# A change to a kernel

A Trainium2 kernel in raw Bass. Each change is traced through the code before it is run; then its result is given, and at the end why.

## The inputs

From the reference program:

~~~python
D_MODEL = 1024
BATCH = 1
SEQ = 256
DEPTH = 1
RET_HEADS = 4
RET_QK_DIM = 64
RET_V_DIM = 128
RET_CHUNK = 128
RET_WIDTH = RET_HEADS * RET_V_DIM
MOBA_HEADS = 8
MOBA_HEAD_DIM = 64
MOBA_WIDTH = MOBA_HEADS * MOBA_HEAD_DIM
MOBA_BLOCK = 256
MOBA_TOPK = 3
MOBA_QBLOCK = 64
REL_BUCKETS = 32
REL_MAX_DIST = 128
D_FF = -(-8 * D_MODEL // (3 * 256)) * 256
MIX_WIDTH = RET_WIDTH + MOBA_WIDTH
IN_COLS = 2 * RET_HEADS * RET_QK_DIM + 2 * RET_WIDTH + 3 * MOBA_WIDTH
EPS = 1e-6
ROPE_BASE = 10000.0
kernel_name = "hybrid_retention_moba_sandwich_block"
_drawn_inputs = setup_inputs
def setup_inputs(seed: int = 0) -> dict:
    key = jax.random.key(seed)
    ks = jax.random.split(key, 12)
    f32 = jnp.float32
    def w(k, shape, fan_in):
        return jax.random.normal(k, shape, f32) * fan_in ** -0.5
    def gain(k):
        return 1.0 + 0.02 * jax.random.normal(k, (DEPTH, D_MODEL), f32)
    return {
        "x": jax.random.normal(ks[0], (BATCH, SEQ, D_MODEL), f32),
        "w_in": w(ks[1], (DEPTH, D_MODEL, IN_COLS), D_MODEL),
        "w_out": w(ks[2], (DEPTH, MIX_WIDTH, D_MODEL), MIX_WIDTH),
        "pre_mix_norm": gain(ks[3]),
        "post_mix_norm": gain(ks[4]),
        "pre_ffn_norm": gain(ks[5]),
        "post_ffn_norm": gain(ks[6]),
        "rel_bias": 0.5 * jax.random.normal(ks[7], (REL_BUCKETS, MOBA_HEADS), f32),
        "w_gate": w(ks[8], (DEPTH, D_MODEL, D_FF), D_MODEL),
        "w_up": w(ks[9], (DEPTH, D_MODEL, D_FF), D_MODEL),
        "w_down": w(ks[10], (DEPTH, D_FF, D_MODEL), D_FF),
    }
def setup_inputs(seed=0):
    import zlib
    import numpy as np
    out = dict(_drawn_inputs(seed))
    spreads = {}
    factors = {'post_mix_norm': 3.484, 'pre_ffn_norm': 3.235, 'post_ffn_norm': 4.753}
    for name, (base, spread) in spreads.items():
        noise = np.random.default_rng([zlib.crc32(name.encode()), seed]).standard_normal(out[name].shape)
        drawn = base * np.exp(spread * noise) if base else spread * noise
        out[name] = __import__('jax').numpy.asarray(drawn.astype(out[name].dtype))
    for name, factor in factors.items():
        out[name] = (out[name] * factor).astype(out[name].dtype)
    return out
~~~

## The kernel

This version passes the check below. Parts that the changes do not touch are left out, as marked.

~~~python
import math
from contextlib import ExitStack
import numpy as np
import concourse.bass as bass
from concourse import mybir
F32 = mybir.dt.float32
F32R = mybir.dt.float32r
BF16 = mybir.dt.bfloat16
ALU = mybir.AluOpType
ACT = mybir.ActivationFunctionType
AX_X = mybir.AxisListType.X
P = 128
D = 1024
S = 256
NT = S // P
NK = D // P
RH, RD, RV = 4, 64, 128
MH, MD = 8, 64
MB = MH * MD // P
IN_COLS = 2 * RH * RD + 2 * RH * RV + 3 * MH * MD
DFF = -(-8 * D // (3 * 256)) * 256
EPS = 1e-6
BUCKETS, MAX_DIST = 32, 128
CW = 512
UNIT = 1024
RQK_COL, RV_COL, RG_COL, MQ_COL, MK_COL, MV_COL = range(6)
ORDER = [MQ_COL, MK_COL, MV_COL, RQK_COL, RV_COL, RG_COL]
NG = IN_COLS // CW
UPG = NK * CW // UNIT
KPU = UNIT // CW
N_IN = NG * UPG
WOUT_K = [4, 5, 6, 7, 0, 1, 2, 3]
N_OUT = len(WOUT_K)
FG = 256
NF = DFF // FG
GU = NK * 2 * FG // UNIT
DN = FG * D // (P * UNIT)
PER = GU + DN
RAW = 6
RING = 8
DRING = 4
HALVED = 4
WARM = 10
LEAD = 5
LO_UNITS = {16: [], 17: [21], 18: [22], 19: [23, 24]}
MASKED = 1e30
REV = 2 * P + S // 2
Q_T, K_T, S0, RQK_T = 6, 9, 10, 18
PT_LAG, PV_LAG = 2, 3
RS_SLOT = {19: [0], 20: [1, 2], 21: [3]}
RS_BANK = [0, 0, 1, 0]
RPV_SLOT = {21: [0, 1], 22: [2, 3]}
MIX_T = 22
def backwards(ap):
    *outer, (step, n) = [list(d) for d in ap.ap]
    return bass.AP(ap.tensor, ap.offset + (n - 1) * step, [*outer, [-step, n]])
def hybrid_layer(nc, xt, x, g_post_mix, g_pre_ffn, g_post_ffn, rel_bias,
                 w_in, w_out, w_gu, w_dn, ident_c, rope_c, decay_c, bucket_c, bias_row, out):
    with ExitStack() as ctx:
        def sb(name, shape, dt=F32, scope=ctx):
            return scope.enter_context(nc.sbuf_tensor(name, shape, dt))
        def sem(name):
            return ctx.enter_context(nc.semaphore(name))
        raw = sb("raw", [P, RAW, UNIT])
        w_hi = sb("w_hi", [P, RING, UNIT], F32R)
        w_lo = sb("w_lo", [P, RING, UNIT], F32R)
        a_hi = sb("a_hi", [P, NK, S], F32R)
        a_lo = sb("a_lo", [P, NK, S], F32R)
        m_hi = sb("m_hi", [P, NK, S], F32R)
        m_lo = sb("m_lo", [P, NK, S], F32R)
        xs = sb("xs", [P, NT, D])
        xg = sb("xg", [P, NT, D])
        gm = sb("gm", [P, D])
        gp = sb("gp", [P, D])
        gf = sb("gf", [P, D])
        junk = sb("junk", [P, CW])
        ident = sb("ident", [P, P])
        ms = sb("ms", [P, 4, NT, 2])
        va = sb("va", [P, 4, NT])
        rstd = sb("rstd", [P, 4, NT])
        nq = sb("nq", [P, NT])
        half = sb("half", [P, RH])
        warm = sb("warm", [P, RH])
        X_, MIX_, X1_, F_ = range(4)
        RET_ = 4
        FACTORS = [(what, t) for what in (X_, RET_, MIX_, X1_, F_) for t in range(NT)]
        with ExitStack() as attn:
            v = sb("v", [P, NT, CW], scope=attn)
            rv = sb("rv", [P, NT, CW], scope=attn)
            decay = sb("decay", [P, RH, 3 * P], scope=attn)
            rope = sb("rope", [P, NT, 3, RD // 2], scope=attn)
            lmin = sb("lmin", [P, NT, MH], scope=attn)
            esum = sb("esum", [P, NT, MH], scope=attn)
            erec = sb("erec", [P, NT, MH], scope=attn)
            rms4 = sb("rms4", [P, NT, RH], scope=attn)
            rs4 = sb("rs4", [P, NT, RH], scope=attn)
            with ExitStack() as early:
                qn = sb("qn", [P, NT, CW], scope=early)
                kn = sb("kn", [P, NT, CW], scope=early)
                xT = sb("xT", [P, NK + NK * S], scope=early)
                rel = sb("rel", [BUCKETS + 1, MH], scope=early)
                bucket = sb("bucket", [BUCKETS + 1, REV], scope=early)
                brow = sb("brow", [MH, REV], scope=early)
            with ExitStack() as late:
                rot = sb("rot", [P, NT, CW], scope=late)
                rot_b = sb("rot_b", [P, CW], scope=late)
                rT = sb("rT", [P, 4, S], scope=late)
                rs = sb("rs", [P, RH, 3 * P], scope=late)
                with ExitStack() as mid:
                    bias = sb("bias", [P, MH, S], scope=mid)
                    qT = sb("qT", [P, MB, S], scope=mid)
                    kT = sb("kT", [P, MB, S], scope=mid)
                    pr = sb("pr", [P, 3, 3 * P], scope=mid)
                    pT = sb("pT", [P, 2, 3 * P], scope=mid)
                with ExitStack() as tail:
                    ret = sb("ret", [P, NT, CW], scope=tail)
                    gate = sb("gate", [P, NT, CW], scope=tail)
                    mix = sb("mix", [P, NT, D], scope=tail)
        with ExitStack() as ffn:
            d_hi = sb("d_hi", [P, DRING, UNIT], F32R, scope=ffn)
            d_lo = sb("d_lo", [P, DRING, UNIT], F32R, scope=ffn)
            h_hi = sb("h_hi", [P, NT, DN, P], F32R, scope=ffn)
            h_lo = sb("h_lo", [P, NT, DN, P], F32R, scope=ffn)
            sil = sb("sil", [P, NT, FG], scope=ffn)
            hid = sb("hid", [P, NT, FG], scope=ffn)
            res = sb("res", [P, NT, D], scope=ffn)
        bank01 = ctx.enter_context(nc.psum_tensor("bank01", [P, 2, CW], F32))
        bank23 = ctx.enter_context(nc.psum_tensor("bank23", [P, 2, CW], F32))
        bank45 = ctx.enter_context(nc.psum_tensor("bank45", [P, 2, CW], F32))
        bank67 = ctx.enter_context(nc.psum_tensor("bank67", [P, 2, CW], F32))
        pj = [bank01, bank23]
        wk = bank45
        po = bank67
        ro = bank01
        pm = [bank67, bank23]
        ph = bank45
        pg = bank01
        pt = bank45
        pf = [bank67, bank23]
        raw_half = [sem(f"raw_half{i}") for i in range(HALVED)]
        raw_loaded = [sem(f"raw_loaded{i}") for i in range(RAW)]
# ... lines 142 to 153 left out
        gp_loaded = sem("gp_loaded")
        gf_loaded = sem("gf_loaded")
        ident_loaded = sem("ident_loaded")
        rope_loaded = sem("rope_loaded")
# ... lines 158 to 168 left out
        var_ready = sem("var_ready")
        half_ready = sem("half_ready")
        rstd_ready = sem("rstd_ready")
# ... lines 172 to 175 left out
        v_nat = sem("v_nat")
        rv_nat = sem("rv_nat")
        rot_ready = sem("rot_ready")
        gate_ready = sem("gate_ready")
        q_turned = sem("q_turned")
        k_turned = sem("k_turned")
        r_turned = sem("r_turned")
        qT_ready = sem("qT_ready")
        kT_ready = sem("kT_ready")
        rT_ready = sem("rT_ready")
        s_done = sem("s_done")
        l_ready = sem("l_ready")
        p_ready = sem("p_ready")
        pt_done = sem("pt_done")
        pT_ready = sem("pT_ready")
        pv_done = sem("pv_done")
        rs_done = sem("rs_done")
        rs_ready = sem("rs_ready")
        ro_done = sem("ro_done")
# ... lines 195 to 200 left out
        wm_done = sem("wm_done")
        xg_ready = sem("xg_ready")
        hg_ready = sem("hg_ready")
        hg_turned = sem("hg_turned")
# ... lines 205 to 208 left out
        x1_ready = sem("x1_ready")
        gu_done = sem("gu_done")
        sil_ready = [sem(f"sil_ready{t}") for t in range(NT)]
        hid_ready = [sem(f"hid_ready{t}") for t in range(NT)]
# ... lines 213 to 220 left out
        def gu_n(g, s):
            return N_IN + N_OUT + GU + PER * (g - 1) + s
        def dn_n(g, j):
            if isinstance(g, int) and g == NF - 1:
                return N_IN + N_OUT + GU + PER * g + j
            return N_IN + N_OUT + GU + PER * g + GU + j
        assert PER == RAW
        def gain(k):
            return xT[:, k:k + 1]
        def x_block(k):
            return xT[:, NK + k * S:NK + (k + 1) * S]
        def wait_x_block(eng, k):
            if k == 0:
                eng.wait_ge(xt_first, 16)
            elif k == 1 or k % KPU == 0:
                eng.wait_ge(xt_loaded[k // KPU], 16)
        def wait_raw(eng, n, rounds=0):
            eng.wait_ge(raw_loaded[n % RAW], 16 * rounds + 16 * (n // RAW + 1))
        def wait_factor(eng, what, t):
            eng.wait_ge(rstd_ready, FACTORS.index((what, t)) + 1)
        def wait_projection(eng, group, t):
            if t == 0:
                eng.wait_ge(proj_done, group + 1)
            else:
                eng.wait_ge(w_used, UPG * (group + 1))
        def wait_mixer(eng, t, c):
            if (t, c) == (1, 1):
                eng.wait_ge(w_used, N_IN + N_OUT)
            else:
                eng.wait_ge(wm_done, 2 * t + c + 1)
        def wait_gate_up(eng, g, t):
            if t == 0:
                eng.wait_ge(gu_done, g + 1)
            else:
                eng.wait_ge(w_used, GU * g + (N_IN + N_OUT + GU))
        def wait_down(eng, g, t):
            if t == 0:
                eng.wait_ge(dn_done, g + 1)
            else:
                eng.wait_ge(d_used, DN * g + DN)
        block = ctx.enter_context(nc.Block())
        @block.sync
        def _(sp):
            def load(n, slot, src):
                if not (isinstance(n, int) and n < RAW):
                    sp.wait_ge(lo_ready, n - RAW + 1)
                sp.dma_start(raw[:, slot, :], src).then_inc(raw_loaded[slot], 16)
            def load_x(k0, k1, done):
                a, b = (NK + k0 * S if k0 else 0), NK + k1 * S
                sp.dma_start(xT[:, a:b], xt[:, a:b]).then_inc(done, 16)
            for n in range(N_IN):
                if 5 <= n < 5 + NT:
                    sp.dma_start(xs[:, n - 5, :], x[(n - 5) * P:(n - 4) * P, :]).then_inc(x_loaded[n - 5], 16)
                if n == 6:
                    sp.dma_start(ident[:, :], ident_c).then_inc(ident_loaded, 16)
                if n < HALVED:
                    for i in range(KPU):
                        sp.dma_start(raw[:, n, i * CW:(i + 1) * CW], w_in[n][:, i * CW:(i + 1) * CW]
                                     ).then_inc(raw_half[n] if i == 0 else raw_loaded[n], 16)
                        if n == 0:
# ... lines 281 to 287 left out
                    load(n, n % RAW, w_in[n])
                if n == 12:
                    sp.dma_start(rope[:, :, :, :], rope_c).then_inc(rope_loaded, 16)
                if n == 15:
                    sp.dma_start(decay[:, :, :], decay_c).then_inc(decay_loaded, 16)
                if n == 16:
                    sp.dma_start(gp[:, :], g_pre_ffn.broadcast_to([P, D])).then_inc(gp_loaded, 16)
                if n == 18:
                    sp.dma_start(gm[:, :], g_post_mix.broadcast_to([P, D])).then_inc(gm_loaded, 16)
                if n == 20:
                    sp.dma_start(gf[:, :], g_post_ffn.broadcast_to([P, D])).then_inc(gf_loaded, 16)
            for i in range(N_OUT):
                load(N_IN + i, (N_IN + i) % RAW, w_out[i])
            base = N_IN + N_OUT
            for s in range(GU):
                load(base + s, (base + s) % RAW, w_gu[s])
            def group(g, n0):
                for s in range(GU):
                    load(gu_n(g, s), (n0 + s) % RAW, w_gu[GU * g + s])
                for j in range(DN):
                    load(dn_n(g - 1, j), (n0 + GU + j) % RAW, w_dn[DN * (g - 1) + j])
            group(1, gu_n(1, 0))
            group(2, gu_n(2, 0))
            with sp.Fori(3, NF - 1, 2) as g:
                group(g, gu_n(3, 0))
                group(g + 1, gu_n(4, 0))
            for j in range(DN):
                load(dn_n(NF - 1, j), dn_n(NF - 1, j) % RAW, w_dn[DN * (NF - 1) + j])
            for t in range(NT):
                for c in range(2):
                    sp.wait_ge(res_ready, 2 * t + c + 1)
                    sp.dma_start(out[t * P:(t + 1) * P, c * CW:(c + 1) * CW],
                                 res[:, t, c * CW:(c + 1) * CW]).then_inc(out_stored, 16)
            sp.wait_ge(out_stored, 16 * 2 * NT)
        @block.gpsimd
        def _(pool):
            def factor(i):
                what, t = FACTORS[i]
                src = rms4[:, t, :] if what == RET_ else va[:, what, t:t + 1]
                dst = rs4[:, t, :] if what == RET_ else rstd[:, what, t:t + 1]
                pool.wait_ge(var_ready, i + 1)
                pool.tensor_tensor(dst, src, half[:, 0:src.shape[1]], ALU.pow).then_inc(rstd_ready, 1)
            pool.memset(rel[BUCKETS:BUCKETS + 1, :], 1.0).then_inc(rel_one, 1)
            pool.wait_ge(rel_one, 1)
            pool.memset(half[:, :], -0.5).then_inc(half_ready, 1)
            pool.wait_ge(half_ready, 1)
            pool.dma_start(rel[0:BUCKETS, :], rel_bias).then_inc(rel_loaded, 16)
            pool.dma_start(bucket[:, :], bucket_c).then_inc(rel_loaded, 16)
            pool.wait_ge(brow_ready, 1)
            pool.dma_start(bias_row, brow[:, :]).then_inc(brow_stored, 16)
            for i in range(NT):
                factor(i)
            pool.wait_ge(brow_stored, 16)
            pool.wait_ge(x_lo, NK)
            pool.dma_start(bias[:, :, :], bass.AP(bias_row.tensor, 0, [[1, P], [REV, MH], [1, S]])
                           ).then_inc(bias_loaded, 16)
            pool.wait_ge(gp_loaded, 16)
            pool.wait_ge(gm_loaded, 16)
            for t in range(NT):
                pool.wait_ge(x_loaded[t], 16)
                pool.tensor_tensor(xg[:, t, :], xs[:, t, :], gp[:, :], ALU.mult).then_inc(xg_ready, 1)
            pool.wait_ge(xg_ready, NT)
            pool.tensor_tensor(gp[:, :], gm[:, :], gp[:, :], ALU.mult).then_inc(xg_ready, 1)
            for what in (RET_, MIX_):
                for t in range(NT):
                    factor(FACTORS.index((what, t)))
            for t in range(NT):
                for c in range(2):
                    cols = slice(c * CW, (c + 1) * CW)
                    pool.wait_ge(mixn_ready, 2 * t + c + 1)
                    pool.tensor_tensor(xs[:, t, cols], xs[:, t, cols], mix[:, t, cols], ALU.add
                                       ).then_inc(x1_ready, 1)
                factor(FACTORS.index((X1_, t)))
# ... lines 361 to 363 left out
        def _(act):
            def hi_in(n):
                wait_raw(act, n)
                if n >= RING:
                    act.wait_ge(w_used, n - RING + 1)
                act.activation(w_hi[:, n % RING, :], raw[:, n % RAW, :], ACT.Copy).then_inc(hi_ready, 1)
            squared = [0]
            def squares(what, t, c, src):
                if squared[0]:
                    act.wait_ge(sq_done, squared[0])
                squared[0] += 1
                act.activation(junk[:, 0:CW], src, ACT.Square, scale=1.0 / math.sqrt(D),
                               accum_out=ms[:, what, t, c:c + 1]).then_inc(sq_done, 1)
            act.wait_ge(half_ready, 1)
            act.activation(warm[:, :], half[:, :], ACT.Copy).then_inc(warmed, 1)
            for i in range(NK // KPU):
                for k in range(KPU * i, KPU * (i + 1)):
                    if i < HALVED:
                        cols = slice(k % KPU * CW, (k % KPU + 1) * CW)
                        if k % KPU == 0:
                            act.wait_ge(raw_half[i], 16)
                        else:
                            wait_raw(act, i)
                        act.activation(w_hi[:, i, cols], raw[:, i, cols], ACT.Copy
                                       ).then_inc(hi_half if k % KPU == 0 else hi_ready, 1)
                    wait_x_block(act, k)
                    act.activation(a_hi[:, k, :], x_block(k), ACT.Copy, scale=gain(k)).then_inc(x_hi, 1)
                if i >= HALVED:
                    hi_in(i)
            hi_in(4)
            def rows_out(dst, group, scale, done):
                for t in range(NT):
                    wait_projection(act, group, t)
                    act.activation(dst[:, t, :], pj[group % 2][:, t, :], ACT.Copy,
                                   scale=scale(t)).then_inc(done, 1)
            def turned_out(dst, src, turned, done, order=lambda ap: ap):
                for t in range(NT):
                    act.wait_ge(turned, t + 1)
                    act.activation(dst[:, :, t * P:(t + 1) * P],
                                   order(src[:, t, :].rearrange("p (b i) -> p b i", i=P)), ACT.Copy
                                   ).then_inc(done, 1)
            def r_x(t):
                return rstd[:, X_, t:t + 1]
            for u in range(N_IN):
                if 0 <= u - (S0 + 1) < MH:
                    h = u - (S0 + 1)
                    act.wait_ge(l_ready, h + 1)
                    for t, (a, b) in enumerate([(0, P), (P, 3 * P)]):
                        act.activation(pr[:, h % 3, a:b], pr[:, h % 3, a:b], ACT.Exp,
                                       bias=lmin[:, t, h:h + 1], scale=-1.0,
                                       accum_out=esum[:, t, h:h + 1]).then_inc(p_ready, 1)
                if u == Q_T + 1:
                    turned_out(qT, wk, q_turned, qT_ready, order=backwards)
                if u == K_T + 1:
                    turned_out(kT, wk, k_turned, kT_ready)
                hi_in(u + LEAD)
                if u == 0:
                    act.wait_ge(brow_done, 1)
                    act.activation(brow[:, :], wk[0:MH, 0, 0:REV], ACT.Copy).then_inc(brow_ready, 1)
                if u < NT:
                    act.wait_ge(w_used, 1)
                    act.wait_ge(x_loaded[u], 16)
                    for c in range(2):
                        squares(X_, u, c, xs[:, u, c * CW:(c + 1) * CW])
                if u == UPG:
                    act.wait_ge(nq_ready, 1)
                    wait_factor(act, X_, NT - 1)
                    rows_out(qn, 0, lambda t: nq[:, t:t + 1], q_nat)
                if u == 2 * UPG:
                    rows_out(kn, 1, r_x, k_nat)
                if u == 3 * UPG:
                    rows_out(v, 2, r_x, v_nat)
                if u == RQK_T + 1:
                    turned_out(rT, bank23, r_turned, rT_ready)
                if u == 5 * UPG:
                    rows_out(rv, 4, r_x, rv_nat)
                if u == MIX_T + 1:
                    for t, b in ((0, 1), (1, 0)):
                        act.wait_ge(mix_turned, t + 1)
                        act.activation(m_hi[:, 4:8, t * P:(t + 1) * P],
                                       backwards(wk[:, b, :].rearrange("p (b i) -> p b i", i=P)), ACT.Copy
                                       ).then_inc(mhi_ready, 1)
                    act.wait_ge(ro_done, RH)
                    for t in range(NT):
                        act.activation(ret[:, t, :], ro[:, t, :], ACT.Square, scale=1.0 / math.sqrt(RV)
# ... lines 449 to 454 left out
            for t, b in ((0, 1), (1, 0)):
                act.wait_ge(mix_turned, NT + t + 1)
                act.activation(m_hi[:, 0:4, t * P:(t + 1) * P],
                               wk[:, b, :].rearrange("p (b i) -> p b i", i=P), ACT.Copy
                               ).then_inc(mhi_ready, 1)
            for s in range(GU):
                hi_in(N_IN + N_OUT + s)
            def mixer_squares(t, c):
                wait_mixer(act, t, c)
                squares(MIX_, t, c, pm[t][:, c, :])
            def a_hi_part(t, c):
                act.wait_ge(hg_turned, 2 * t + c + 1)
                act.activation(a_hi[:, 4 * c:4 * c + 4, t * P:(t + 1) * P],
                               ph[:, c, :].rearrange("p (b i) -> p b i", i=P), ACT.Copy
                               ).then_inc(ahi_ready, 1)
            def x1_squares(t):
                for c in range(2):
                    act.wait_ge(x1_ready, 2 * t + c + 1)
                    squares(X1_, t, c, xs[:, t, c * CW:(c + 1) * CW])
# ... lines 474 to 479 left out
            def hi_gu(g, s, g0):
                n0 = gu_n(g0, s)
                wait_raw(act, n0, g - g0)
                a0 = N_IN + N_OUT + GU * g0 + s
                act.wait_ge(w_used, N_IN + N_OUT + GU * g + s - RING + 1)
                act.activation(w_hi[:, a0 % RING, :], raw[:, n0 % RAW, :], ACT.Copy).then_inc(hi_ready, 1)
            def hi_dn(g, j, g0):
                n0 = dn_n(g0, j)
                wait_raw(act, n0, g - g0)
                if not (isinstance(g, int) and DN * g + j < DRING):
                    act.wait_ge(d_used, DN * g + j - DRING + 1)
                act.activation(d_hi[:, (DN * g0 + j) % DRING, :], raw[:, n0 % RAW, :], ACT.Copy
                               ).then_inc(hi_ready, 1)
            def silu(g, t):
                wait_gate_up(act, g, t)
                if not (isinstance(g, int) and g == 0):
                    act.wait_ge(hid_ready[t], g)
                act.activation(sil[:, t, :], pg[:, t, 0:FG], ACT.Silu, scale=rstd[:, X1_, t:t + 1]
                               ).then_inc(sil_ready[t], 1)
            def h_hi_part(g, t):
                act.wait_ge(h_turned[t], g + 1)
                if not (isinstance(g, int) and g == 0):
                    wait_down(act, g - 1, t)
                act.activation(h_hi[:, t, :, :], pt[:, t, 0:FG].rearrange("p (b i) -> p b i", i=P),
                               ACT.Copy).then_inc(hhi_ready[t], 1)
            def group(g, g0, more=True):
                if more:
                    for s in range(GU - 1):
                        hi_gu(g + 1, s, g0 + 1)
                silu(g, 0)
                h_hi_part(g - 1, 1)
                if more:
                    hi_gu(g + 1, GU - 1, g0 + 1)
                for j in range(DN):
                    hi_dn(g, j, g0)
                silu(g, 1)
                h_hi_part(g, 0)
# ... lines 517 to 542 left out
        def _(dve):
            steps = [0]
            def small(ins):
                steps[0] += 1
                ins.then_inc(stat, 1)
                dve.wait_ge(stat, steps[0])
            def lo_in(n):
                dve.wait_ge(hi_ready, n + 1)
                dve.tensor_tensor(w_lo[:, n % RING, :], raw[:, n % RAW, :],
                                  w_hi[:, n % RING, :].bitcast(F32), ALU.subtract).then_inc(lo_ready, 1)
            def factor(what, t, squared):
                dve.wait_ge(sq_done, squared)
                dve.tensor_scalar(va[:, what, t:t + 1], ms[:, what, t, 0:1], ms[:, what, t, 1:2], EPS,
                                  ALU.add, ALU.add).then_inc(var_ready, 1)
            dve.memset(junk[:, 0:CW // 2], 0.0).then_inc(zeros_ready, 1)
            for i in range(NK // KPU):
                for k in range(KPU * i, KPU * (i + 1)):
# ... lines 560 to 572 left out
            def rotary(t):
# ... lines 574 to 578 left out
                def table(i, n):
                    return rope[:, t, i:i + 1, :].broadcast_to([P, n, half])
# ... lines 581 to 585 left out
                small(dve.scalar_tensor_tensor(out=turned[:, :, 1, :], in0=halves[:, :, 0, :], scalar=r,
                                               in1=table(1, 2 * RH), op0=ALU.mult, op1=ALU.mult))
                dve.tensor_tensor(rot[:, t, :], rot[:, t, :], rot_b[:, :], ALU.add).then_inc(rot_ready, 1)
                dve.wait_ge(rot_ready, t + 1)
            def logits(h):
                dve.wait_ge(s_done, h + 1)
                if h >= 3:
                    dve.wait_ge(pt_done, h - 2)
                for t, (a, b) in enumerate([(0, P), (P, 3 * P)]):
                    ins = dve.tensor_tensor_reduce(out=pr[:, h % 3, a:b], in0=wk[:, 0, a:b],
                                                   in1=bias[:, h, P - t * P:S], scale=1.0,
                                                   scalar=3.0e38, op0=ALU.add, op1=ALU.min,
                                                   accum_out=lmin[:, t, h:h + 1])
                ins.then_inc(l_ready, 1)
            for u in range(N_IN):
# ... lines 601 to 604 left out
                if 0 <= u - (S0 + PT_LAG + 1) < MH:
                    h = u - (S0 + PT_LAG + 1)
                    dve.wait_ge(pt_done, h + 1)
                    if h >= 2:
                        dve.wait_ge(pv_done, h - 1)
                    dve.tensor_copy(pT[:, h % 2, :], wk[:, 1, 0:3 * P]).then_inc(pT_ready, 1)
                if u == 4 * UPG:
                    dve.wait_ge(rope_loaded, 16)
# ... lines 613 to 624 left out
                for h in RS_SLOT.get(u - 1, []):
                    if h == 0:
                        dve.wait_ge(decay_loaded, 16)
                    dve.wait_ge(rs_done, h + 1)
                    dve.tensor_tensor(rs[:, h, :], wk[:, RS_BANK[h], 0:3 * P], decay[:, h, :], ALU.mult
                                      ).then_inc(rs_ready, 1)
                if u == S0 + PV_LAG + MH:
                    dve.wait_ge(p_ready, NT * MH)
                    small(dve.reciprocal(erec[:, :, :], esum[:, :, :]))
                    dve.wait_ge(pv_done, MH)
                    for t in range(NT):
                        dve.tensor_tensor(mix[:, t, CW:D].rearrange("p (h e) -> p h e", e=MD),
# ... lines 637 to 676 left out
            def scaled(t):
                if t == 0:
                    dve.wait_ge(xg_ready, NT + 1)
                for c in range(2):
                    cols = slice(c * CW, (c + 1) * CW)
# ... lines 682 to 698 left out
            def a_lo_part(t, c):
                dve.wait_ge(ahi_ready, 2 * t + c + 1)
                dve.tensor_tensor(a_lo[:, 4 * c:4 * c + 4, t * P:(t + 1) * P],
                                  ph[:, c, :].rearrange("p (b i) -> p b i", i=P),
                                  a_hi[:, 4 * c:4 * c + 4, t * P:(t + 1) * P].bitcast(F32), ALU.subtract
                                  ).then_inc(alo_ready, 1)
            def residual(t):
                for c in range(2):
                    cols = slice(c * CW, (c + 1) * CW)
                    dve.scalar_tensor_tensor(out=mix[:, t, cols], in0=pm[t][:, c, :],
                                             scalar=rstd[:, MIX_, t:t + 1], in1=gm[:, cols],
                                             op0=ALU.mult, op1=ALU.mult).then_inc(mixn_ready, 1)
# ... lines 711 to 713 left out
            def lo_gu(g, s, g0):
                n0 = gu_n(g0, s)
                slot = (N_IN + N_OUT + GU * g0 + s) % RING
                dve.wait_ge(hi_ready, gu_n(g, s) + 1)
                dve.tensor_tensor(w_lo[:, slot, :], raw[:, n0 % RAW, :], w_hi[:, slot, :].bitcast(F32),
                                  ALU.subtract).then_inc(lo_ready, 1)
            def lo_dn(g, j, g0):
                n0 = dn_n(g0, j)
                slot = (DN * g0 + j) % DRING
                dve.wait_ge(hi_ready, dn_n(g, j) + 1)
                dve.tensor_tensor(d_lo[:, slot, :], raw[:, n0 % RAW, :], d_hi[:, slot, :].bitcast(F32),
                                  ALU.subtract).then_inc(lo_ready, 1)
            def hidden(g, t):
                dve.wait_ge(sil_ready[t], g + 1)
                if not (isinstance(g, int) and g == 0):
                    dve.wait_ge(h_turned[t], g)
                dve.scalar_tensor_tensor(out=hid[:, t, :], in0=pg[:, t, FG:2 * FG],
                                         scalar=rstd[:, X1_, t:t + 1], in1=sil[:, t, :],
                                         op0=ALU.mult, op1=ALU.mult).then_inc(hid_ready[t], 1)
            def h_lo_part(g, t):
                dve.wait_ge(hhi_ready[t], g + 1)
                dve.tensor_tensor(h_lo[:, t, :, :], pt[:, t, 0:FG].rearrange("p (b i) -> p b i", i=P),
                                  h_hi[:, t, :, :].bitcast(F32), ALU.subtract).then_inc(hlo_ready[t], 1)
            def group(g, g0, more=True):
                if more:
                    for s in range(GU - 1):
                        lo_gu(g + 1, s, g0 + 1)
                hidden(g, 0)
                h_lo_part(g - 1, 1)
                if more:
                    lo_gu(g + 1, GU - 1, g0 + 1)
                for j in range(DN):
                    lo_dn(g, j, g0)
                hidden(g, 1)
                h_lo_part(g, 0)
# ... lines 749 to 768 left out
            h_lo_part(NF - 1, 1)
            dve.wait_ge(gf_loaded, 16)
            for t in range(NT):
                for c in range(2):
# ... lines 773 to 775 left out
                    else:
                        factor(F_, t, 14 + 2 * t)
                    dve.tensor_tensor(res[:, t, cols], pf[t][:, c, :], gf[:, cols], ALU.mult
                                      ).then_inc(res_part, 1)
                wait_factor(dve, F_, t)
                dve.wait_ge(res_part, 2 * t + 2)
                for c in range(2):
                    cols = slice(c * CW, (c + 1) * CW)
                    dve.scalar_tensor_tensor(out=res[:, t, cols], in0=res[:, t, cols],
                                             scalar=rstd[:, F_, t:t + 1], in1=xs[:, t, cols],
                                             op0=ALU.mult, op1=ALU.add).then_inc(res_ready, 1)
        @block.tensor
        def _(pe):
            def product(acc, hi, lo, wh, wl, first, last):
                pe.matmul(acc, hi, wh, start=first, stop=False)
                pe.matmul(acc, hi, wl, start=False, stop=False)
                return pe.matmul(acc, lo, wh, start=False, stop=last)
            def tile(t):
                return slice(t * P, (t + 1) * P)
            def turn(dst, src, blocks, done):
                for b in range(blocks):
                    ins = pe.transpose(dst[:, b * P:(b + 1) * P], src[:, b * P:(b + 1) * P], ident[:, :])
                ins.then_inc(done, 1)
            zeros = junk[:, 0:CW // 2].bitcast(BF16)
            pe.wait_ge(zeros_ready, 1)
            for _ in range(WARM):
                pe.matmul(bank67[:, 0, :], zeros[:, 0:P], zeros[:, 0:CW], start=True, stop=True)
            def first_unit(u):
                for i in range(KPU):
                    k, cols = KPU * u + i, slice(i * CW, (i + 1) * CW)
                    pe.wait_ge(hi_half if i == 0 else hi_ready, u + 1)
                    pe.wait_ge(x_hi, k + 1)
                    for t in range(NT):
                        pe.matmul(pj[0][:, t, :], a_hi[:, k, tile(t)], w_hi[:, u, cols],
                                  start=(k == 0), stop=False)
                    pe.wait_ge(lo_half if i == 0 else lo_ready, u + 1)
                    for t in range(NT):
                        pe.matmul(pj[0][:, t, :], a_hi[:, k, tile(t)], w_lo[:, u, cols],
                                  start=False, stop=False)
                    pe.wait_ge(x_lo, k + 1)
                    for t in range(NT):
                        ins = pe.matmul(pj[0][:, t, :], a_lo[:, k, tile(t)], w_hi[:, u, cols],
                                        start=False, stop=(k == NK - 1))
                        if t == 0 and k == NK - 1:
                            ins.then_inc(proj_done, 1)
                ins.then_inc(w_used, 1)
            def head_rows(h):
                return slice(64 * (h % 2), 64 * (h % 2) + 64)
            for u in range(N_IN):
                g, s = divmod(u, UPG)
                if u < HALVED:
                    first_unit(u)
                else:
                    pe.wait_ge(lo_ready, u + 1)
                for t in range(0 if u < HALVED else NT):
                    if s == 0:
                        if g == 2:
                            pe.wait_ge(q_nat, t + 1)
                        if g == 3:
                            pe.wait_ge(k_nat, t + 1)
                        if g == 4:
                            pe.wait_ge(v_nat, t + 1)
                        if g == 5:
                            pe.wait_ge(rT_ready, t + 1)
                    for i in range(KPU):
                        k = KPU * s + i
                        if g == 0 and t == 0:
                            pe.wait_ge(x_lo, k + 1)
                        ins = product(pj[g % 2][:, t, :], a_hi[:, k, tile(t)], a_lo[:, k, tile(t)],
                                      w_hi[:, u % RING, i * CW:(i + 1) * CW],
                                      w_lo[:, u % RING, i * CW:(i + 1) * CW],
                                      first=(k == 0), last=(k == NK - 1))
                    if s == UPG - 1 and t == 0:
# ... lines 849 to 851 left out
                if u == 1:
                    pe.wait_ge(rel_one, 1)
                    pe.wait_ge(rel_loaded, 32)
                    pe.matmul(wk[0:MH, 0, 0:REV], rel[:, :], bucket[:, :], start=True, stop=True
                              ).then_inc(brow_done, 1)
                if u == Q_T:
                    pe.wait_ge(ident_loaded, 16)
                    pe.wait_ge(brow_ready, 1)
                    for t in range(NT):
                        pe.wait_ge(q_nat, t + 1)
                        turn(wk[:, t, :], qn[:, t, :], MB, q_turned)
                if u == K_T:
                    for t in range(NT):
                        pe.wait_ge(k_nat, t + 1)
                        pe.wait_ge(qT_ready, t + 1)
                        turn(wk[:, t, :], kn[:, t, :], MB, k_turned)
                if 0 <= u - S0 < MH:
                    h = u - S0
                    rows, b = head_rows(h), h // 2
                    if h == 0:
                        pe.wait_ge(kT_ready, NT)
                    else:
                        pe.wait_ge(l_ready, h)
                    pe.matmul(wk[:, 0, 0:P], qT[rows, b, tile(0)], kT[rows, b, tile(0)],
                              start=True, stop=True)
                    pe.matmul(wk[:, 0, P:3 * P], qT[rows, b, tile(1)], kT[rows, b, :],
                              start=True, stop=True).then_inc(s_done, 1)
                if 0 <= u - (S0 + PT_LAG) < MH:
                    h = u - (S0 + PT_LAG)
                    pe.wait_ge(p_ready, NT * (h + 1))
                    if h > 0:
                        pe.wait_ge(pT_ready, h)
                    turn(wk[:, 1, :], pr[:, h % 3, :], 3, pt_done)
                if 0 <= u - (S0 + PV_LAG) < MH:
                    h = u - (S0 + PV_LAG)
                    cols = slice(h * MD, (h + 1) * MD)
                    pe.wait_ge(pT_ready, h + 1)
                    if h == 0:
                        pe.wait_ge(v_nat, NT)
                    pe.matmul(po[:, 0, cols], pT[:, h % 2, 0:P], v[:, 0, cols], start=True, stop=True)
                    pe.matmul(po[:, 1, cols], pT[:, h % 2, P:2 * P], v[:, 0, cols], start=True, stop=False)
                    pe.matmul(po[:, 1, cols], pT[:, h % 2, 2 * P:3 * P], v[:, 1, cols],
                              start=False, stop=True).then_inc(pv_done, 1)
                if u == RQK_T:
                    for t in range(NT):
                        pe.wait_ge(rot_ready, t + 1)
                        turn(bank23[:, t, :], rot[:, t, :], 4, r_turned)
                for h in RS_SLOT.get(u, []):
                    rows, b = head_rows(h), h // 2
                    if h == 0:
                        pe.wait_ge(rT_ready, NT)
                        pe.wait_ge(l_ready, MH)
                    elif h == 2:
                        pe.wait_ge(pT_ready, MH)
                    else:
                        pe.wait_ge(rs_ready, 1 if h == 1 else 2)
                    pe.matmul(wk[:, RS_BANK[h], 0:2 * P], rT[rows, 2 + b, tile(0)], rT[rows, b, :],
                              start=True, stop=True)
                    pe.matmul(wk[:, RS_BANK[h], 2 * P:3 * P], rT[rows, 2 + b, tile(1)],
                              rT[rows, b, tile(1)], start=True, stop=True).then_inc(rs_done, 1)
                for h in RPV_SLOT.get(u, []):
                    cols = slice(h * RV, (h + 1) * RV)
                    if h == 0:
                        pe.wait_ge(rv_nat, NT)
                    pe.wait_ge(rs_ready, h + 1)
                    pe.matmul(ro[:, 0, cols], rs[:, h, 0:P], rv[:, 0, cols], start=True, stop=True)
                    pe.matmul(ro[:, 1, cols], rs[:, h, P:2 * P], rv[:, 0, cols], start=True, stop=False)
                    pe.matmul(ro[:, 1, cols], rs[:, h, 2 * P:3 * P], rv[:, 1, cols],
                              start=False, stop=True).then_inc(ro_done, 1)
                if u == MIX_T:
                    for t, b in ((0, 1), (1, 0)):
                        pe.wait_ge(mix_ready, t + 1)
                        pe.wait_ge(rs_ready, 3 if b else 4)
                        turn(wk[:, b, :], mix[:, t, CW:D], 4, mix_turned)
            def mixer(t, part, c, between=None):
                for i in range(4 * part, 4 * part + 4):
                    k, n = WOUT_K[i], N_IN + i
                    if t == 0:
                        pe.wait_ge(lo_ready, n + 1)
                    ins = product(pm[t][:, c, :], m_hi[:, k, tile(t)], m_lo[:, k, tile(t)],
                                  w_hi[:, n % RING, c * CW:(c + 1) * CW],
                                  w_lo[:, n % RING, c * CW:(c + 1) * CW],
# ... lines 934 to 936 left out
                    if between and i == 4 * part + 1:
                        between()
                return ins
            for t, b in ((0, 1), (1, 0)):
                pe.wait_ge(mlo_ready, t + 1)
# ... lines 942 to 946 left out
                pe.wait_ge(mlo_ready, t + 1)
                turn(wk[:, b, :], mix[:, t, 0:CW], 4, mix_turned)
            pe.wait_ge(mlo_ready, NT + 1)
            for c in range(2):
                mixer(0, 1, c).then_inc(wm_done, 1)
            pe.wait_ge(mlo_ready, 2 * NT)
            def turn_scaled(t, c):
                pe.wait_ge(hg_ready, 2 * t + c + 1)
                if t == 1:
                    pe.wait_ge(alo_ready, c + 1)
                turn(ph[:, c, :], xg[:, t, c * CW:(c + 1) * CW], 4, hg_turned)
# ... lines 958 to 960 left out
            def gate_up(g, t, g0, hook=None):
                if not (isinstance(g, int) and g == 0):
                    pe.wait_ge(hid_ready[t], g)
                for s in range(GU):
# ... lines 965 to 977 left out
                    elif s == GU - 1:
                        ins.then_inc(gu_done, 1)
                    if hook:
                        hook(s)
            def turn_hidden(g, t):
                pe.wait_ge(hid_ready[t], g + 1)
                if not (isinstance(g, int) and g == 0):
                    pe.wait_ge(hlo_ready[t], g)
                turn(pt[:, t, :], hid[:, t, :], DN, h_turned[t])
# ... lines 987 to 1005 left out
            def group(g, g0):
                gate_up(g, 0, g0)
                turn_hidden(g - 1, 1)
                down(g - 1, 0, g0 - 1)
                gate_up(g, 1, g0)
                turn_hidden(g, 0)
                down(g - 1, 1, g0 - 1)
            def scaled_hook(s):
                if s >= 2:
                    turn_scaled(1, s - 2)
# ... lines 1016 to 1026 left out
def _bucket(n):
    exact = BUCKETS // 2
    far = exact + (np.log(np.maximum(n, 1).astype(np.float32) / np.float32(exact))
                   / np.float32(math.log(MAX_DIST / exact)) * np.float32(BUCKETS - exact)).astype(np.int32)
    return np.where(n < exact, n, np.minimum(far, BUCKETS - 1))
# ... lines 1032 to 1050 left out
    def a(name):
        return np.asarray(i[name])
# ... lines 1053 to 1069 left out
def kernel(**inputs):
    import concourse.bacc as bacc
    from concourse.bass_utils import run_bass_kernel_spmd
    arrays = {k: np.ascontiguousarray(v) for k, v in {**_laid_out(inputs), **_constants()}.items()}
    nc = bacc.Bacc("TRN2", target_bir_lowering=False, num_devices=1)
    args = {k: nc.dram_tensor(f"in_{k}", v.shape, mybir.dt.from_np(v.dtype), kind="ExternalInput").ap()
            for k, v in arrays.items()}
    args["bias_row"] = nc.dram_tensor("bias_row", (MH, REV), F32, kind="Internal").ap()
    args["out"] = nc.dram_tensor("out", (S, D), F32, kind="ExternalOutput").ap()
    hybrid_layer(nc, **args)
    r = run_bass_kernel_spmd(nc, [{f"in_{k}": v for k, v in arrays.items()}], core_ids=[0])
    return r.results[0]["out"].reshape(1, S, D)
~~~

## The check

Each version is built for the chip and then run in the instruction-level simulator with its race detector on. The run must end, and the outputs must be finite and agree with the reference within bounds. A version can fail by a data race, a semaphore race, a deadlock, NaN or inf, wrong values, a read of memory that it has not written, or a refusal by the build. The simulator fills memory that was never written with NaN and refuses most reads of bytes that still belong to an earlier tile. The race detector takes semaphore waits and drains, with what follows from them, as order. Queue order serves between TensorE's matmuls and transposes, except in the row-tile case below; on another engine it does not order a compute instruction's write after an earlier compute instruction's read, whatever the distance. It also counts as data races, when nothing orders them, two engines on one PSUM bank and 32-partition quadrant, reads included; two matmuls from different row tiles of one tiling mode into one bank and quadrant; and two Pool instructions in which different Q7 cores both read or both write the same 16 partitions, the cores being counted from each operand's start partition. A wait on an engine's compute instruction covers its earlier compute instructions. Most reads of SBUF or PSUM bytes last written under another tensor's name are refused, padding included.

## Change 1, to the kernel above

~~~diff
--- before.py
+++ after.py
@@ -72,8 +72,8 @@
         xg = sb("xg", [P, NT, D])
         gm = sb("gm", [P, D])
         gp = sb("gp", [P, D])
-        gf = sb("gf", [P, D])
         junk = sb("junk", [P, CW])
+        rot_b = junk
         ident = sb("ident", [P, P])
         ms = sb("ms", [P, 4, NT, 2])
         va = sb("va", [P, 4, NT])
@@ -103,13 +103,13 @@
                 brow = sb("brow", [MH, REV], scope=early)
             with ExitStack() as late:
                 rot = sb("rot", [P, NT, CW], scope=late)
-                rot_b = sb("rot_b", [P, CW], scope=late)
-                rT = sb("rT", [P, 4, S], scope=late)
+                rk = sb("rk", [P, RH // 2, S], scope=late)
+                rqz = sb("rqz", [P, RH, S], scope=late)
                 rs = sb("rs", [P, RH, 3 * P], scope=late)
                 with ExitStack() as mid:
                     bias = sb("bias", [P, MH, S], scope=mid)
                     qT = sb("qT", [P, MB, S], scope=mid)
-                    kT = sb("kT", [P, MB, S], scope=mid)
+                    kz = sb("kz", [P, MH, S], scope=mid)
                     pr = sb("pr", [P, 3, 3 * P], scope=mid)
                     pT = sb("pT", [P, 2, 3 * P], scope=mid)
                 with ExitStack() as tail:
@@ -124,6 +124,7 @@
             sil = sb("sil", [P, NT, FG], scope=ffn)
             hid = sb("hid", [P, NT, FG], scope=ffn)
             res = sb("res", [P, NT, D], scope=ffn)
+            gf = sb("gf", [P, D], scope=ffn)
         bank01 = ctx.enter_context(nc.psum_tensor("bank01", [P, 2, CW], F32))
         bank23 = ctx.enter_context(nc.psum_tensor("bank23", [P, 2, CW], F32))
         bank45 = ctx.enter_context(nc.psum_tensor("bank45", [P, 2, CW], F32))
@@ -182,6 +183,8 @@
         r_turned = sem("r_turned")
         qT_ready = sem("qT_ready")
         kT_ready = sem("kT_ready")
+        kz_zeroed = sem("kz_zeroed")
+        rqz_zeroed = sem("rqz_zeroed")
         rT_ready = sem("rT_ready")
         s_done = sem("s_done")
         l_ready = sem("l_ready")
@@ -294,8 +297,6 @@
                     sp.dma_start(gp[:, :], g_pre_ffn.broadcast_to([P, D])).then_inc(gp_loaded, 16)
                 if n == 18:
                     sp.dma_start(gm[:, :], g_post_mix.broadcast_to([P, D])).then_inc(gm_loaded, 16)
-                if n == 20:
-                    sp.dma_start(gf[:, :], g_post_ffn.broadcast_to([P, D])).then_inc(gf_loaded, 16)
             for i in range(N_OUT):
                 load(N_IN + i, (N_IN + i) % RAW, w_out[i])
             base = N_IN + N_OUT
@@ -308,6 +309,8 @@
                     load(dn_n(g - 1, j), (n0 + GU + j) % RAW, w_dn[DN * (g - 1) + j])
             group(1, gu_n(1, 0))
             group(2, gu_n(2, 0))
+            sp.wait_ge(gu_done, 1)
+            sp.dma_start(gf[:, :], g_post_ffn.broadcast_to([P, D])).then_inc(gf_loaded, 16)
             with sp.Fori(3, NF - 1, 2) as g:
                 group(g, gu_n(3, 0))
                 group(g + 1, gu_n(4, 0))
@@ -333,6 +336,9 @@
             pool.wait_ge(half_ready, 1)
             pool.dma_start(rel[0:BUCKETS, :], rel_bias).then_inc(rel_loaded, 16)
             pool.dma_start(bucket[:, :], bucket_c).then_inc(rel_loaded, 16)
+            for odd in range(2):
+                rows = slice(64 - 64 * odd, 128 - 64 * odd)
+                pool.memset(kz[rows, odd:MH:2, :], 0.0).then_inc(kz_zeroed, 1)
             pool.wait_ge(brow_ready, 1)
             pool.dma_start(bias_row, brow[:, :]).then_inc(brow_stored, 16)
             for i in range(NT):
@@ -348,6 +354,10 @@
                 pool.tensor_tensor(xg[:, t, :], xs[:, t, :], gp[:, :], ALU.mult).then_inc(xg_ready, 1)
             pool.wait_ge(xg_ready, NT)
             pool.tensor_tensor(gp[:, :], gm[:, :], gp[:, :], ALU.mult).then_inc(xg_ready, 1)
+            pool.wait_ge(k_turned, NT)
+            for odd in range(2):
+                rows = slice(64 - 64 * odd, 128 - 64 * odd)
+                pool.memset(rqz[rows, odd:RH:2, :], 0.0).then_inc(rqz_zeroed, 1)
             for what in (RET_, MIX_):
                 for t in range(NT):
                     factor(FACTORS.index((what, t)))
@@ -415,7 +425,13 @@
                 if u == Q_T + 1:
                     turned_out(qT, wk, q_turned, qT_ready, order=backwards)
                 if u == K_T + 1:
-                    turned_out(kT, wk, k_turned, kT_ready)
+                    for t in range(NT):
+                        act.wait_ge(k_turned, t + 1)
+                        for odd in range(2):
+                            rows = slice(64 * odd, 64 * odd + 64)
+                            act.activation(kz[rows, odd:MH:2, t * P:(t + 1) * P],
+                                           wk[rows, t, :].rearrange("p (b i) -> p b i", i=P), ACT.Copy
+                                           ).then_inc(kT_ready, 1)
                 hi_in(u + LEAD)
                 if u == 0:
                     act.wait_ge(brow_done, 1)
@@ -434,7 +450,15 @@
                 if u == 3 * UPG:
                     rows_out(v, 2, r_x, v_nat)
                 if u == RQK_T + 1:
-                    turned_out(rT, bank23, r_turned, rT_ready)
+                    for t in range(NT):
+                        act.wait_ge(r_turned, t + 1)
+                        src = bank23[:, t, :].rearrange("p (b i) -> p b i", i=P)
+                        toks = slice(t * P, (t + 1) * P)
+                        for odd in range(2):
+                            rows = slice(64 * odd, 64 * odd + 64)
+                            act.activation(rqz[rows, odd:RH:2, toks], src[rows, 0:RH // 2, :], ACT.Copy
+                                           ).then_inc(rT_ready, 1)
+                        act.activation(rk[:, :, toks], src[:, RH // 2:RH, :], ACT.Copy).then_inc(rT_ready, 1)
                 if u == 5 * UPG:
                     rows_out(rv, 4, r_x, rv_nat)
                 if u == MIX_T + 1:
@@ -819,8 +843,6 @@
                         if t == 0 and k == NK - 1:
                             ins.then_inc(proj_done, 1)
                 ins.then_inc(w_used, 1)
-            def head_rows(h):
-                return slice(64 * (h % 2), 64 * (h % 2) + 64)
             for u in range(N_IN):
                 g, s = divmod(u, UPG)
                 if u < HALVED:
@@ -836,7 +858,7 @@
                         if g == 4:
                             pe.wait_ge(v_nat, t + 1)
                         if g == 5:
-                            pe.wait_ge(rT_ready, t + 1)
+                            pe.wait_ge(rT_ready, 3 * (t + 1))
                     for i in range(KPU):
                         k = KPU * s + i
                         if g == 0 and t == 0:
@@ -867,14 +889,14 @@
                         turn(wk[:, t, :], kn[:, t, :], MB, k_turned)
                 if 0 <= u - S0 < MH:
                     h = u - S0
-                    rows, b = head_rows(h), h // 2
+                    b = h // 2
                     if h == 0:
-                        pe.wait_ge(kT_ready, NT)
+                        pe.wait_ge(kz_zeroed, 2)
+                        pe.wait_ge(kT_ready, 2 * NT)
                     else:
                         pe.wait_ge(l_ready, h)
-                    pe.matmul(wk[:, 0, 0:P], qT[rows, b, tile(0)], kT[rows, b, tile(0)],
-                              start=True, stop=True)
-                    pe.matmul(wk[:, 0, P:3 * P], qT[rows, b, tile(1)], kT[rows, b, :],
+                    pe.matmul(wk[:, 0, 0:P], qT[:, b, tile(0)], kz[:, h, tile(0)], start=True, stop=True)
+                    pe.matmul(wk[:, 0, P:3 * P], qT[:, b, tile(1)], kz[:, h, :],
                               start=True, stop=True).then_inc(s_done, 1)
                 if 0 <= u - (S0 + PT_LAG) < MH:
                     h = u - (S0 + PT_LAG)
@@ -897,18 +919,19 @@
                         pe.wait_ge(rot_ready, t + 1)
                         turn(bank23[:, t, :], rot[:, t, :], 4, r_turned)
                 for h in RS_SLOT.get(u, []):
-                    rows, b = head_rows(h), h // 2
+                    b = h // 2
                     if h == 0:
-                        pe.wait_ge(rT_ready, NT)
+                        pe.wait_ge(rqz_zeroed, 2)
+                        pe.wait_ge(rT_ready, 3 * NT)
                         pe.wait_ge(l_ready, MH)
                     elif h == 2:
                         pe.wait_ge(pT_ready, MH)
                     else:
                         pe.wait_ge(rs_ready, 1 if h == 1 else 2)
-                    pe.matmul(wk[:, RS_BANK[h], 0:2 * P], rT[rows, 2 + b, tile(0)], rT[rows, b, :],
+                    pe.matmul(wk[:, RS_BANK[h], 0:2 * P], rk[:, b, tile(0)], rqz[:, h, :],
                               start=True, stop=True)
-                    pe.matmul(wk[:, RS_BANK[h], 2 * P:3 * P], rT[rows, 2 + b, tile(1)],
-                              rT[rows, b, tile(1)], start=True, stop=True).then_inc(rs_done, 1)
+                    pe.matmul(wk[:, RS_BANK[h], 2 * P:3 * P], rk[:, b, tile(1)],
+                              rqz[:, h, tile(1)], start=True, stop=True).then_inc(rs_done, 1)
                 for h in RPV_SLOT.get(u, []):
                     cols = slice(h * RV, (h + 1) * RV)
                     if h == 0:
~~~

### Trace

1. The hunks in order.
- `gf` leaves the outer scope; `rot_b` becomes a second Python name for `junk`.
- `rot_b`, `rT` give way to `rk` [128,2,256] and `rqz` [128,4,256]; `kT` gives way to `kz` [128,8,256].
- `gf` joins scope `ffn`.
- New semaphores `kz_zeroed`, `rqz_zeroed`.
- The `gf` load at `n == 20` goes, with no wait of its own; it returns after `group(2, ...)` behind `gu_done >= 1`.
- Pool: two memsets on `kz`; later `k_turned >= NT` and two memsets on `rqz`.
- ACT: four copies from `wk` (banks 4, 5) into `kz`; six from `bank23` into `rqz`, `rk`.
- PE: `head_rows` goes; new counts on `rT_ready`, `kT_ready`; score matmuls contract over 128 rows.
The bodies of `rotary`, `gate_up`, `mixer`, `down` and `scaled` are partly left out.

2. Space, in bytes per partition, padding aside. Outer scope: 24576 + 65536 + 32768 + 16384 + 8192 + 2048 + 512 + 168 = 150184, which is 4096 less than before. The fixed part of `attn`: 4096 + 4096 + 6144 + 768 + 256 = 15360. Let E be the base of `early` and `late`. `late`: `rot` 0–4096, `rk` 4096–6144, `rqz` 6144–10240, `rs` 10240–16384, `bias` 16384–24576, `qT` 24576–28672, `kz` 28672–36864, `pr` to 41472, `pT` to 44544. Peak: 150184 + 15360 + 44544 = 210088, below about 208 KiB. The old peak was 154280 + 15360 + 40448 = 210088, the same number. `ffn` needs 49152 + 4096 = 53248, below 59904.

3. Does `kz` sit on live bytes? `early` holds `qn` 0–4096, `kn` 4096–8192, `xT` 8192–16416, then `rel`, `bucket`, `brow` to 19520. `kz` starts at 28672, so the early memsets hit free bytes. `mix` (24576–32768) later covers half of `kz`; its first printed write follows `dve.wait_ge(pv_done, MH)`, an increment PE makes after its last score matmul.

4. Is all of `kz` written before PE reads it? Memset `odd=0`: rows 64–127, heads 0,2,4,6. Memset `odd=1`: rows 0–63, heads 1,3,5,7. ACT `odd=0`: rows 0–63, even heads; `odd=1`: rows 64–127, odd heads; both token tiles. The four pieces are disjoint and fill the tensor. `kT_ready` reaches 2·2 = 4 = `2 * NT`, and PE at `h == 0` waits for it and for `kz_zeroed >= 2`. That wait also frees banks 4 and 5 from ACT's reads before the score matmul writes bank 4. For h = 3, b = 1: `qT[:, 1]` rows 64–127 meet head 3's keys, rows 0–63 meet zeros. The product is unchanged.

5. The Pool neighbours of the `kz` memsets. The check counts as a race two Pool instructions in which different Q7 cores both write the same 16 partitions, cores counted from the operand's start partition. The first memset has `rows = slice(64, 128)`: core 0 writes partitions 64–79, and so on to core 3 on 112–127. Before it stands `pool.memset(half[:, :], -0.5)`, with core 4 on 64–79; `pool.wait_ge(half_ready, 1)` closes that pair. The second memset covers partitions 0–63, which the first does not touch.

6. After the memsets Pool runs `wait_ge(brow_ready, 1)`, a DMA, then `factor(0)`: `wait_ge(var_ready, 1)` and `pool.tensor_tensor(dst, ...)` with `dst = rstd[:, X_, 0:1]`, which starts at partition 0, so core 4 writes 64–79. Core 0 wrote those partitions in the first memset. Does a wait order the two? `brow_ready` comes from ACT at u = 0, after `brow_done` from PE at u = 1, which waits on `rel_one` and `rel_loaded`; both belong to Pool work issued before the memsets. `var_ready` 1 comes from DVE's `factor` after `sq_done`, from ACT's squares at u = 0. The only wait on `kz_zeroed` is PE's at u = `S0` = 10. That point cannot precede `factor(0)`: PE needs `q_nat` at u = 6, and ACT gives it only after `wait_factor(act, X_, NT - 1)`. Pool itself never waits on `kz_zeroed`. The Trainium skill, "GPSIMD Engine Reference", states that consecutive Pool instructions are no barrier between cores: a core starts the next instruction while others still write. The existing `pool.wait_ge(rel_one, 1)` between the partition-32 memset and the `half` memset has the shape of the guard that is absent here. The pair memset/`factor(0)` is unordered on every schedule.

7. The `rqz` memsets. Their bytes overlap `kn` (6144–8192) and `xT` (8192–10240). `pool.wait_ge(k_turned, NT)` covers PE's reads of `kn`; the earlier `pool.wait_ge(x_lo, NK)` covers DVE's reads of `xT`, the link to ACT's reads lying in left-out lines. The Pool instruction in front is `pool.tensor_tensor(gp[:, :], gm[:, :], gp[:, :], ...)`, which raises `xg_ready` to 3 and writes 64–79 from core 4. Pool waited only for `xg_ready >= 2`, and `k_turned` does not follow from value 3. The memset on rows 64–127 writes there from core 0: a second pair of the kind in step 6, met later.

8. `rqz` and `rk` contents. Blocks 0–1 of `bank23[:, t]` go to `rqz` by parity, blocks 2–3 to `rk`, matching the old `rT[rows, b]` and `rT[rows, 2 + b]`. `rT_ready` rises 3 per tile: 3, then 6. PE waits for 6 at u = 19, and for 3 and 6 at u = 20 before group 5 overwrites `bank23`. `rk` lies over `kn`; ACT writes it after `r_turned`, which PE raises after `k_turned`. Operands are legal: ACT reads PSUM at partition 0 or 64, and Pool touches SBUF only.

9. `rot_b` as `junk`. ACT writes `junk` in the X squares at u = 0, 1; DVE's `factor` waits on `sq_done`, and its `X_` calls are left out. ACT's next squares come in the mixer, after `act.wait_ge(r_turned, t + 1)`, which follows PE's wait on `rot_ready`, the increment of DVE's last read of `rot_b`. The tensor name is one, so no read crosses names in the printed lines.

10. `gf` occupies E+33792 to E+37888, over the end of `kz` and the start of `pr`, clear of `mix`. The load waits on `gu_done >= 1`, a PE increment after all attention matmuls and after PE's waits on `p_ready`. Group 0's gate/up weights are issued before that wait, so it can be met. DVE reads after `gf_loaded >= 16`.

11. Space, counts, coverage and values hold. Two Pool pairs lack order by the check's core rule. The first, the `kz[64:128]` memset against `factor(0)`, is certain and comes early; the `gp` product against the `rqz` memset comes second. The forecast is a data race reported on Pool, with the residual doubt being whether the detector applies the core rule across different tensors.

Verdict before the run: it fails with a data race (chance of passing: 12 in 100).

### Result

The version failed with a data race.

~~~text
RaceCondition: Serialization hazard (Pool instruction with Q7 core 0 writing SBUF partitions 64-79 then Pool instruction with Q7 core 4 writing SBUF partitions 64-79): the earlier instruction is Pool instruction #9 and engine Pool is only synchronized with Pool instructions through #6 when the current instruction issues; two Q7 cores both reading, or both writing, the same 16 SBUF partitions at the same time can corrupt data and hang the Pool engine (seen on trn2 hardware). Make the Pool engine wait for the earlier instruction's completion before it issues the current one.
Earlier instruction:
I-316 :  PL Memset out=[dt.float32@kz_set+131072:[[2048, 64], [512, 4], [1, 256]]] mode=Const constant=0  update:S[kz_zeroed]++1
Current instruction:
I-321 :  PL TensorTensor wait:S[var_ready]>=1 out=[dt.float32@rstd_set:[[8, 128], [1, 1]]] in=[dt.float32@va_set:[[8, 128], [1, 1]], dt.float32@half_set:[[4, 128], [1, 1]]] op=AluOpType.pow  update:S[rstd_ready]++1
~~~

## Trying a fix

Step 6 found it: I-316, #9, is the `kz[64:128]` memset, core 0 on 64-79; I-321 is `factor(0)`, core 4; Pool is synchronized only through #6. Pool must await `kz_zeroed`. Step 7's pair needs `xg_ready` at `NT + 1` before the `rqz` memset.

~~~diff
--- before.py
+++ after.py
@@ -340,4 +340,5 @@
                 rows = slice(64 - 64 * odd, 128 - 64 * odd)
                 pool.memset(kz[rows, odd:MH:2, :], 0.0).then_inc(kz_zeroed, 1)
+            pool.wait_ge(kz_zeroed, 2)
             pool.wait_ge(brow_ready, 1)
             pool.dma_start(bias_row, brow[:, :]).then_inc(brow_stored, 16)
@@ -356,4 +357,5 @@
             pool.tensor_tensor(gp[:, :], gm[:, :], gp[:, :], ALU.mult).then_inc(xg_ready, 1)
             pool.wait_ge(k_turned, NT)
+            pool.wait_ge(xg_ready, NT + 1)
             for odd in range(2):
                 rows = slice(64 - 64 * odd, 128 - 64 * odd)
~~~

Both waits count Pool's own earlier instructions, so neither can deadlock, and both core pairs become ordered. No space or count changes. The `rqz` memsets against `factor` for `RET_` should already be ordered: PE waits on `rqz_zeroed`, and `ro_done` leads through ACT to `var_ready`, likely through left-out DVE lines. The remaining risk is a fault in the reused bytes of `junk`, `rk` or `gf` that the first stop hid. Chance of passing: 87 in 100.

The patched version passed the check.

The run confirms that the patch cures the fault; the patched version was not run on a chip. It also bears out the forecast's guess at left-out lines: without an added wait on `rqz_zeroed`, no race with `factor` for `RET_` was reported. Neither hunk was run alone. Pool now finishes the `kz` memsets before issuing the `bias_row` DMA; the wait could stand just before the first `factor` loop instead.

## Why change 1 failed

The check's core rule decides: two Pool instructions in which different Q7 cores write the same 16 partitions need an order, with cores counted from the operand's start partition. Before the change, `rel_one` closed the memset that starts at partition 32, and the `half` memset starts at partition 0, as `factor(0)` does, so both use the same core for each partition.

The message reports corruption and hangs on trn2.

The trace in hindsight. One count was false: step 11 says that two Pool pairs lack order. `factor(1)` also writes 64–79 from core 4 and waits only on `var_ready`, and ACT needs it before PE can reach u = 10, so it too is unordered against the `kz[64:128]` memset. The added wait on `kz_zeroed` covers both.

Step 6 decided the case. The result settles step 11's doubt: the rule holds across different tensors, `kz` and `rstd`. Step 7's second pair is ordered in the patched version, which waits on `xg_ready` for `NT + 1`; whether that pair fails alone was not run.

Left-out lines carried step 6's source of `var_ready` 1, step 7's link to ACT's `xT` reads, and step 9 on `rotary` and the next squares. The sums of steps 2, 3 and 10 recount correctly.

To carry over. When a change adds a Pool instruction, or changes the partition at which its operand starts, compare its start partition with those of the Pool instructions before and after it, even on other tensors. Check that Pool's own waits, directly or through a chain, or an explicit drain on Pool between the two, cover the completion of the earlier one of each pair in which different cores both read or both write the same 16 partitions; a wait on a different engine that Pool never learns of does not count.
